# A change to a kernel

A Trainium2 kernel in raw Bass. Each change is traced through the code before it is run; then its result is given, and at the end why.

## The inputs

From the reference program:

~~~python
D_MODEL = 1024
BATCH = 1
SEQ = 1024
DEPTH = 2
DEC_BATCH = 8
DEC_SEQ = 8
PAST_LEN = 1024
PAGE_SIZE = 128
N_EVEN = (DEPTH + 1) // 2
N_ODD = DEPTH // 2
H_A = 8
DH_A = 64
FOX_W = H_A * DH_A
Q_BLOCK = 128
H_B = 8
DH_B = 64
RW_W = H_B * DH_B
R_W = 64
R_A = 64
R_V = 32
R_G = 128
RW_GN_EPS = 64e-5
H_C = 8
DK_C = 128
DV_C = 128
GDN_K = H_C * DK_C
GDN_V = H_C * DV_C
GDN_QKV = 2 * GDN_K + GDN_V
CONV_C = 4
GDN_CHUNK = 64
D_FF = 2816
CONV_F = 3
EPS = 1e-6
FOX_COLS = 4 * FOX_W + H_A
RW_COLS = 3 * RW_W + R_W + R_A + R_G
EV_IN = FOX_COLS + RW_COLS
EV_MIX = FOX_W + RW_W
OD_IN = GDN_QKV + GDN_V + 2 * H_C
kernel_name = 'fox_rwkv7_gdn_convffn_hybrid_step'
F32 = jnp.float32
~~~

The reference program's inputs, by name, type and shape:

~~~text
x_prompt: float32 [1, 1024, 1024]
x_sample: float32 [8, 8, 1024]
cache_fox_k: float32 [1, 80, 128, 8, 64]
cache_fox_v: float32 [1, 80, 128, 8, 64]
cache_fox_logf: float32 [1, 80, 128, 8]
state_rwkv: float32 [1, 8, 8, 64, 64]
state_rwkv_shift: float32 [1, 8, 1792]
state_gdn: float32 [1, 8, 8, 128, 128]
state_gdn_conv: float32 [1, 8, 3, 3072]
state_ffn_conv: float32 [2, 8, 2, 5632]
page_table: int32 [8, 8]
norm_mix: float32 [2, 1024]
norm_ffn: float32 [2, 1024]
norm_out: float32 [1024]
ev_w_in: float32 [1, 1024, 3848]
ev_w_out: float32 [1, 1024, 1024]
fox_b_f: float32 [1, 8]
fox_q_gain: float32 [1, 64]
fox_k_gain: float32 [1, 64]
rw_mu: float32 [1, 1792]
rw_w0: float32 [1, 512]
rw_w2: float32 [1, 64, 512]
rw_a0: float32 [1, 512]
rw_a2: float32 [1, 64, 512]
rw_g2: float32 [1, 128, 512]
rw_k_k: float32 [1, 512]
rw_k_a: float32 [1, 512]
rw_r_k: float32 [1, 8, 64]
rw_ln_w: float32 [1, 512]
rw_ln_b: float32 [1, 512]
rw_v0: float32 [0, 512]
rw_v1: float32 [0, 512, 32]
rw_v2: float32 [0, 32, 512]
od_w_in: float32 [1, 1024, 4112]
od_w_out: float32 [1, 1024, 1024]
gdn_conv_w: float32 [1, 4, 3072]
gdn_A_log: float32 [1, 8]
gdn_dt_bias: float32 [1, 8]
gdn_norm_w: float32 [1, 128]
ffn_w_up: float32 [2, 1024, 5632]
ffn_conv_w: float32 [2, 3, 5632]
ffn_conv_b: float32 [2, 5632]
ffn_w_down: float32 [2, 2816, 1024]
~~~

## The kernel

This version passes the check below. Parts that the changes do not touch are left out, as marked.

~~~python
from contextlib import ExitStack
import concourse.bass as bass
from concourse import mybir
F32 = mybir.dt.float32
F32R = mybir.dt.float32r
I32 = mybir.dt.int32
ACT = mybir.ActivationFunctionType
ALU = mybir.AluOpType
AX = mybir.AxisListType
P = 128
D = 1024
KD = D // P
# ... lines 13 to 19 left out
H, DH = 8, 64
FOX_W = H * DH
FOX_COLS = 4 * FOX_W + H
RW_W = H * DH
R_W, R_A, R_G = 64, 64, 128
RW_COLS = 3 * RW_W + R_W + R_A + R_G
# ... lines 26 to 29 left out
DK = 128
# ... lines 31 to 36 left out
RW_GN_EPS = 64e-5
# ... lines 38 to 62 left out
class Chain:
    def __init__(self, eng, sem, per=0):
        self.eng, self.sem, self.per, self.n, self.base = eng, sem, per, 0, 0
    def turn(self, i):
        self.base, self.n = i * self.per, 0
    def __call__(self, ins):
        self.n += 1
        ins.then_inc(self.sem, 1)
        self.eng.wait_ge(self.sem, self.base + self.n)
    def close(self):
        assert self.n == self.per, (self.n, self.per)
def bc(ap, axis, n):
    shape = list(ap.shape)
    new = ap.unsqueeze(axis)
    shape.insert(axis, n)
    return new.to_broadcast(shape)
# ... lines 79 to 194 left out
def norm(nc, C, name, xT, gain, xh, xl, conv=None):
# ... lines 196 to 204 left out
        (g_in, filled, squared_a, squared_d, summed, meaned, rooted, diagonal, spreads, normed, high, low) = (
            ph.sem(n) for n in ("g_in", "filled", "squared_a", "squared_d", "summed", "meaned", "rooted",
                                "diagonal", "spreads", "normed", "high", "low"))
# ... lines 208 to 276 left out
def project_rows(nc, name, xh, xl, w, cw, n, dst):
    with Phase(nc, name) as ph:
# ... lines 279 to 286 left out
        high, low, summed, evicted, pace = (ph.sem(s) for s in ("high", "low", "summed", "evicted", "pace"))
# ... lines 288 to 362 left out
def project_back(nc, name, srcs, mh, ml, w, xT):
    with Phase(nc, name) as ph:
# ... lines 365 to 370 left out
        high, low, summed, added, pace = (ph.sem(n) for n in ("high", "low", "summed", "added", "pace"))
# ... lines 372 to 433 left out
def turn_conv(nc, C, ph, state, conv_w, conv_b, T1, prev, cw_sb):
# ... lines 435 to 437 left out
    per = 512 // rows
# ... lines 439 to 450 left out
    def tensor(pe):
        pe.wait_ge(got, 16 * (3 if conv_b is not None else 2))
        for f in range(n_tiles):
            at = f // per * 512 + f % per * rows
# ... lines 455 to 457 left out
    def scalar(act):
        act.wait_ge(turned, 1)
        for f0 in range(0, n_tiles, per):
            m = min(per, n_tiles - f0)
            at = f0 // per * 512
# ... lines 463 to 492 left out
def conv_up(nc, C, name, xh, xl, w, taps, cw_sb, prev, tail, dst=None, wd=None, xT=None):
# ... lines 494 to 497 left out
    R = len(slots)
# ... lines 499 to 501 left out
    with Phase(nc, name) as ph:
# ... lines 503 to 507 left out
        cur = ph.sb("cur", [P, 2, nw])
# ... lines 509 to 609 left out
        def _(act):
# ... lines 611 to 614 left out
            def body(i, first):
                for r, (s, half) in enumerate(slots):
# ... lines 617 to 633 left out
                    act.activation(conv[:, b, 0:SEQ], hp[:, b, 0:SEQ], ACT.Identity, bias=bias,
                                   scale=cur[:, b, 0:1])
# ... lines 636 to 700 left out
def fox_prep(nc, C, p, q_gain, k_gain, b_f, qkA, sog, qTs, kTs, lfs, fk, fv, flf):
    A = DH + 2
    N = NT + 1
    with Phase(nc, "fxp") as ph:
# ... lines 705 to 707 left out
        sq = ph.sb("sq", [P, 2, 2 * H * DH])
# ... lines 709 to 857 left out
def fox_prompt(nc, C, qkA, sog, fv, mixT):
    A = DH + 2
    U = 2 * NT
    with Phase(nc, "fx") as ph:
# ... lines 862 to 870 left out
        S = [ph.ps(f"S{b}", [P, 2, 512]) for b in range(2)]
# ... lines 872 to 874 left out
        (v_in, masked, staged, scored, maxed, expd, turned, copied, valued, rinv, gated, o_turned, mixed) = (
            ph.sem(s) for s in ("v_in", "masked", "staged", "scored", "maxed", "expd", "turned", "copied",
                                "valued", "rinv", "gated", "o_turned", "mixed"))
# ... lines 878 to 941 left out
        def _(act):
            act.sem_inc(expd, 2)
            act.sem_inc(mixed, 1)
            def exp(i, u):
                L = (u % NT + 1) * P
                act.wait_ge(maxed, i * U + (u + 1))
                act.activation(pr[:, u % 2, :L], S[u % 2].rearrange("p a b -> p (a b)")[:, :L], ACT.Exp,
                               bias=mx[:, u:u + 1], accum_out=rs[:, u:u + 1]).then_inc(expd, 1)
# ... lines 950 to 966 left out
        def _(dve):
# ... lines 968 to 991 left out
            def finish(i, u):
                hb, qt = divmod(u, NT)
                b = u
                dve.wait_ge(expd, i * U + (u + 3))
# ... lines 996 to 1005 left out
def fox_sample(nc, C, qTs, kTs, lfs, sog, fv, pool_k, pool_v, pool_lf, page_table, mixT):
    HQ = H * TS
    NK = PAST + TS
    with Phase(nc, "fs") as ph:
# ... lines 1010 to 1036 left out
        S = ph.ps("S", [P, 1024])
# ... lines 1038 to 1043 left out
        (table_in, consts, staged, k_turned, k_copied, scored, l_turned, scanned, shifted, expd, p_turned,
         p_copied, valued, masked, o_turned, reduced, gate_turned) = (ph.sem(s) for s in (
             "table_in", "consts", "staged", "k_turned", "k_copied", "scored", "l_turned", "scanned", "shifted",
             "expd", "p_turned", "p_copied", "valued", "masked", "o_turned", "reduced", "gate_turned"))
        dve_step, pace = ph.sem("dve_step"), ph.sem("pace")
# ... lines 1049 to 1082 left out
        def _(pe):
# ... lines 1084 to 1090 left out
            def body(i, b, j):
# ... lines 1092 to 1099 left out
                pe.wait_ge(shifted, i + 1)
# ... lines 1101 to 1116 left out
                pe.wait_ge(expd, i + 1)
# ... lines 1118 to 1128 left out
                pe.wait_ge(masked, i + 1)
# ... lines 1130 to 1136 left out
        def _(act):
            act.wait_ge(gate_turned, 1)
            act.copy(sgT[:], psK[0][:, :, :NS]).then_inc(k_copied, 2)
            def body(i, b, j):
# ... lines 1141 to 1144 left out
                act.wait_ge(shifted, i + 2)
                act.activation(pr[:], st[:], ACT.Exp, bias=mx[:], accum_out=rs[:]).then_inc(expd, 1)
# ... lines 1147 to 1152 left out
        def _(dve):
            dve.sem_inc(scanned, 1)
            dve.sem_inc(shifted, 1)
# ... lines 1156 to 1168 left out
            dve.tensor_scalar(causal[:], causal[:], 1.0, -NEG, ALU.subtract, ALU.mult).then_inc(consts, 1)
            dve.wait_ge(consts, 7)
            def body(i, b, j):
# ... lines 1172 to 1189 left out
                dve.tensor_reduce(mx[:], st[:], AX.X, ALU.max, negate=True).then_inc(shifted, 1)
                dve.wait_ge(expd, i + 1)
                step(dve.reciprocal(ri[:], rs[:]))
                dve.wait_ge(valued, i + 3)
                dve.scalar_tensor_tensor(om[:], O[:HQ, :], ri[:], headmask.rearrange("p h d -> p (h d)"),
                                         ALU.mult, ALU.mult).then_inc(masked, 1)
# ... lines 1196 to 1201 left out
            dve.wait_ge(dve_step, NB * step.per)
            dve.tensor_tensor(mixT[:, 0:4, SEQ:], red[:], sgT[:], ALU.mult)
GROUP = 4
def inverse_buffers(ph, T):
    return {n: [ph.sb(f"{n}{g}", [T, GROUP, T]) for g in range(2)] for n in ("NL", "X", "XT", "PX")}
# ... lines 1207 to 1213 left out
def inverse_pool(pool, C, I, s, NT_, T, levels, i, pace):
    for l in range(levels):
        for g in range(2):
            n = 2 * l + g
            if l:
                pool.wait_ge(s["p_done"], i * (2 * levels) + (n - 1))
            if l == 1:
# ... lines 1221 to 1227 stand in the diff
        return mm
    def half_heads(ps, lhsT, rhs, l, second):
        for h in range(GROUP):
            mm = pe.matmul(half_columns(ps[:T, h * P:h * P + T], l, second, T), lhsT[:, h, :],
                           half_columns(rhs[:, h, :], l, second, T), start=True, stop=True)
        return mm
    for l in range(levels):
        for g in range(2):
            n = 2 * l + g
            bank = 3 * g
            pe.wait_ge(s["n_level"], i * (2 * levels) + (n + 1))
            if l:
                pe.wait_ge(s["x_added"], i * (2 * levels) + (n - 1))
            ident = C["ident"][:T, :T]
            heads(PS[:, bank], I["NL"][g], lambda h: ident if l == 0 else I["X"][g][:, h, :])\
                .then_inc(s["p_done"], 1)
        for g in range(2):
            if l == 0:
                continue
            n = 2 * l + g
            bank = 3 * g
            pe.wait_ge(s["p_copied"], i * (2 * (levels - 1)) + (n - 1))
# ... lines 1250 to 1255 stand in the diff
            n = 2 * l + g
# ... lines 1257 to 1263 stand in the diff
    for l in range(levels):
        for g in range(2):
            n = 2 * l + g
            X, XT = I["X"][g], I["XT"][g]
            if l == 0:
                dve.wait_ge(s["p_done"], i * (2 * levels) + (n + 1))
                dve.tensor_tensor(X[:], bank(3 * g), ident, ALU.add)
                dve.tensor_tensor(XT[:], I["NL"][g][:], ident, ALU.add).then_inc(s["x_added"], 1)
            else:
                dve.wait_ge(s["x_done"], i * (2 * (levels - 1)) + (n - 1))
                if l < levels - 1:
                    x = half_columns(X[:], l, 0, T)
# ... lines 1276 to 1281 stand in the diff
        s = ph.sem("made")
        block = ph.block()
        @block.gpsimd
        def _(pool):
            step = Chain(pool, s)
# ... lines 1287 to 1293 left out
            for l in range(7):
                step(pool.tensor_tensor(C["join"][:, l, :], blocks[:, l + 1, :], blocks[:, l, :], ALU.subtract))
def rwkv_weights(ph):
    R = {n: ph.sb(n, [P, RW_W]) for n in ("k_k", "k_a", "r_k", "ln_w", "ln_b", "g2")}
    R["mu"] = ph.sb("mu", [P, RW_COLS])
    R["wa0"] = ph.sb("wa0", [P, 2, RW_W])
    R["wa2"] = ph.sb("wa2", [P, 2, RW_W])
    return R
def rwkv(nc, C, sample, R, prw, state_in, shift_in, W, mixT, state_out, shift_out):
    T = NS if sample else P
    NSEQ = NB if sample else 1
    levels = 3 if sample else 7
# ... lines 1306 to 1308 left out
    with Phase(nc, "rs" if sample else "rw") as ph:
        cur = ph.sb("cur", [T, RW_COLS])
        pm = ph.sb("prv", [T, 2 * NB * P if sample else RW_COLS])
        prv, mu = pm[:, :RW_COLS], R["mu"][:T]
        raw = cur if sample else ph.sb("raw", [T, RW_COLS])
        rk = prv[:, 0:RW_W] if sample else ph.sb("rk", [T, RW_W])
        par = {n: R[n][:T] for n in ("k_k", "k_a", "r_k", "ln_w", "ln_b")}
        wa0, wa2, g2 = R["wa0"][:T], R["wa2"], R["g2"]
# ... lines 1317 to 1319 left out
        lowT = ph.sb("lowT", [P, 2, T])
        za = ph.sb("za", [T, 2, RW_W])
        g = ph.sb("g", [T, RW_W])
        gp = ph.sb("gp", [T, RW_W])
        e0, e1, e2 = (ph.sb(n, [T, RW_W]) for n in ("e0", "e1", "e2"))
        kk, sq, kf, bb = (ph.sb(n, [T, RW_W]) for n in ("kk", "sq", "kf", "bb"))
        at, rt = e0, e1
        bt, kt = (ph.sb(n, [T, RW_W]) for n in ("bt", "kt"))
        s8, m8, r8, bon = (ph.sb(n, [T, H]) for n in ("s8", "m8", "r8", "bon"))
# ... lines 1329 to 1332 left out
        u0, u = (ph.sb(n, [T, RW_W]) for n in ("u0", "u"))
        S = ph.sb("S", [P, NSEQ, PR, P])
        S0 = None if sample else ph.sb("S0", [P, PR, P])
        pre = ph.sb("pre", [P, NSEQ, PR, P])
        y = ph.sb("y", [T, RW_W])
        if sample:
            sT = ph.sb("sT", [P, PR, 2, T])
            ux = pm.rearrange("p (n b c) -> p n b c", n=2, b=NB)
        I = inverse_buffers(ph, T)
        PS = ph.ps("PS", [P, 8, 512])
# ... lines 1343 to 1349 stand in the diff
        block = ph.block()
        ident = C["ident"]
        def tiles(eng, body):
# ... lines 1353 to 1359 left out
        def heads(ap):
            return ap.rearrange("p (h d) -> p h d", h=H)
        @block.sync
        def _(sp):
            def load(i):
                sp.dma_start(raw[:], prw[bass.ds(i * P + (tok0 + 1), T), :]).then_inc(s["rows_in"], 16)
                sp.dma_start(prv[:], prw[bass.ds(i * P + tok0, T), :]).then_inc(s["rows_in"], 16)
            load(0)
            if not sample:
                sp.dma_start(mu[:], W["mu"].partition_broadcast(T)).then_inc(s["par_in"], 16)
                for n in ("k_k", "k_a", "r_k"):
                    sp.dma_start(par[n][:], W[n].partition_broadcast(T)).then_inc(s["par_in"], 16)
            sp.wait_ge(s["setup"], 1 if sample else 2)
            if not sample:
                sp.dma_start(wa2[0:R_W, 0, :], W["w2"]).then_inc(s["par_in"], 16)
                sp.dma_start(wa2[R_W:, 1, :], W["a2"]).then_inc(s["par_in"], 16)
# ... lines 1376 to 1382 left out
            if sample:
                sp.wait_ge(s["rows_in"], 32)
                sp.dma_start(prv[0:T:TS, :], shift_in).then_inc(s["rows_in"], 16)
            else:
                with sp.Fori(0, NT - 1) as i:
                    sp.wait_ge(s["shifted"], i + 1)
# ... lines 1389 to 1398 left out
        def _(pool):
# ... lines 1400 to 1405 left out
            if not sample:
                made(pool.memset(wa2[:], 0.0))
# ... lines 1408 to 1414 left out
            made(pool.tensor_tensor(mask[:, 0, :], tri[:T, :T], ident[:T, :T], ALU.subtract))
# ... lines 1416 to 1418 left out
            else:
                made(pool.tensor_copy(cols[:, 0:1], C["tri"][:, 63:64]))
                made(pool.tensor_tensor(cols[:, 1:2], C["ones"][:, 0:1], cols[:, 0:1], ALU.subtract))
                made(pool.memset(cols[:, 2:8], 0.0))
# ... lines 1423 to 1429 stand in the diff
                pool.wait_ge(s["differed"], i + 1)
                pool.tensor_tensor(prv[:], prv[:], mu[:], ALU.mult).then_inc(s["mixed_in"], 1)
            def body(i, last):
                step.turn(i)
                pool.wait_ge(s["squared"], i + 1)
                pool.tensor_tensor(r8[:], m8[:], C["half"][:T, :H], ALU.pow).then_inc(s["kk_rooted"], 1)
                pool.wait_ge(s["tilded"], i + 1)
                step(pool.tensor_tensor(rk[:], cur[:, 0:RW_W], kf[:], ALU.mult))
                pool.tensor_tensor(rk[:], rk[:], par["r_k"][:], ALU.mult).then_inc(s["rk_done"], 1)
                if not last:
# ... lines 1440 to 1445 stand in the diff
            mix(0)
            if not sample:
# ... lines 1448 to 1451 left out
        def _(act):
            act.sem_inc(s["tile_done"], 1)
            if not sample:
                act.dma_start(wa0[:, 0, :], W["w0"].partition_broadcast(T)).then_inc(s["par_in"], 16)
                act.dma_start(wa0[:, 1, :], W["a0"].partition_broadcast(T)).then_inc(s["par_in"], 16)
                act.dma_start(g2[:], W["g2"]).then_inc(s["par_in"], 16)
                for n in ("ln_w", "ln_b"):
                    act.dma_start(par[n][:], W[n].partition_broadcast(T)).then_inc(s["par_in"], 16)
            if sample:
                for b in range(NB):
# ... lines 1462 to 1481 stand in the diff
                for n in range(2):
                    ins = act.copy(arT[:, :, n, :], pairs(PS[:, 4 + n, :])[:, :, :T])
                ins.then_inc(s["ar_copied"], 1)
                if sample:
                    act.wait_ge(s["s_turned"], 1)
                    act.copy(sT[:], PS[:, 3, :].rearrange("p (m a t) -> p m a t", m=PR, a=2)).then_inc(s["s0_done"], 1)
                act.wait_ge(s["u0_sum"], i + 1)
                act.copy(u0[:], PS[:T, 6, :]).then_inc(s["u0_done"], 1)
# ... lines 1490 to 1495 stand in the diff
            for b in range(NSEQ):
                act.wait_ge(s["st_turned"], (NB if sample else 0) + b + 1)
                act.copy(pre[:, b], pairs(PS[:, b % 2, :])).then_inc(s["st_copied"], 1)
        @block.tensor
        def _(pe):
# ... lines 1501 to 1511 left out
            def body(i):
                pe.wait_ge(s["gate_in"], i + 1)
                pe.sem_inc(pace, 1)
                for n in range(2):
                    mm = pe.transpose(PS[:, 6, n * T:(n + 1) * T], cur[:, 3 * RW_W + n * P:3 * RW_W + (n + 1) * P],
                                      ident[:T, :T])
# ... lines 1518 to 1524 stand in the diff
                for m in range(PR):
                    mm = pe.matmul(PS[:, 7, m * 8:(m + 1) * 8], gp[:, m * P:(m + 1) * P], cols[:], start=True,
# ... lines 1527 to 1532 stand in the diff
                        mm = pe.transpose(PS[:, 4 + n, m * P:m * P + T], t[:, m * P:(m + 1) * P], ident[:T, :T])
                mm.then_inc(s["turned"], 1)
                pe.wait_ge(s["ar_copied"], i + 1)
                pe.wait_ge(s["bk_copied"], i + 1)
                if sample:
# ... lines 1538 to 1542 left out
                    mm.then_inc(s["s_turned"], 1)
                    pe.wait_ge(s["s0_done"], 1)
# ... lines 1545 to 1553 left out
                pe.wait_ge(s["masked"], i * 4 + 4)
                pe.wait_ge(s["s0_done"], i + 1)
                def with_state(bank, n):
                    for m in range(PR):
                        c = slice(m * P, (m + 1) * P)
                        if sample:
                            pe.matmul(PS[:T, bank, c], sT[:, m, n, :], ident[:], start=True, stop=False)
                        else:
                            pe.matmul(PS[:T, bank, c], arT[:, m, n, :], S0[:, m, :], start=True, stop=False)
                        for h in (2 * m, 2 * m + 1):
                            hc = slice(h * DH, (h + 1) * DH)
                            if n:
                                pe.matmul(PS[:T, bank, hc], LB[:, h, 1, :], u[:, hc], start=False, stop=False)
                            mm = pe.matmul(PS[:T, bank, hc], LK[:, h, n, :],
# ... lines 1568 to 1575 stand in the diff
                    hc = slice(h * DH, (h + 1) * DH)
                    mm = pe.matmul(PS[:T, 7, hc], I["XT"][h // GROUP][:, h % GROUP, :], u0[:, hc], start=True,
                                   stop=True)
                mm.then_inc(s["u_sum"], 1)
                pe.wait_ge(s["u_done"], i + 1)
                if sample:
                    with_state(6, 1).then_inc(s["ys_sum"], 1)
                    for m in range(PR):
                        pe.wait_ge(s["spread"], m + 1)
                        for half in range(2):
                            for n, t in enumerate((bt, kt)):
# ... lines 1587 to 1589 left out
                        mm.then_inc(s["ys_sum"], 1)
                else:
                    with_state(6, 1)
                    for m in range(PR):
                        c = slice(m * P, (m + 1) * P)
                        pe.matmul(PS[:, 0, c], bt[:, c], u[:, c], start=True, stop=False)
                        mm = pe.matmul(PS[:, 0, c], kt[:, c], cur[:, 2 * RW_W + m * P:2 * RW_W + (m + 1) * P],
                                       start=False, stop=True)
                    mm.then_inc(s["ys_sum"], 1)
                pe.wait_ge(s["y_done"], i + 1)
# ... lines 1600 to 1602 left out
                mm.then_inc(s["y_turned"], 1)
            tiles(pe, body)
            pe.wait_ge(s["state_done"], 2 * NB if sample else NT)
            for b in range(NSEQ):
                if b >= 2:
                    pe.wait_ge(s["st_copied"], b - 1)
                for m in range(PR):
                    mm = pe.transpose(PS[:, b % 2, m * P:(m + 1) * P], S[:, b, m, :], ident[:])
# ... lines 1611 to 1617 stand in the diff
            k_, r_, v_ = cur[:, RW_W:2 * RW_W], cur[:, 0:RW_W], cur[:, 2 * RW_W:3 * RW_W]
            def body(i):
# ... lines 1620 to 1626 stand in the diff
                step(dve.tensor_reduce(s8[:], heads(sq[:]), AX.X, ALU.add))
                dve.tensor_scalar(m8[:], s8[:], 1e-6, None, ALU.add).then_inc(s["squared"], 1)
                dve.wait_ge(s["tanhd"], i + 1)
                gd = cur[:, 3 * RW_W + R_W + R_A:]
# ... lines 1631 to 1654 stand in the diff
                dve.wait_ge(s["rk_done"], i + 1)
                step(dve.tensor_reduce(bon[:], heads(rk[:]), AX.X, ALU.add))
                for n in range(4):
# ... lines 1658 to 1662 left out
                    keep = bc(bc(mask.rearrange("p a t -> p (a t)"), 1, 2), 1, 2)
                    dve.copy_predicated(dst, keep.bitcast(I32), src[:, :, :, :2 * T]).then_inc(s["masked"], 1)
                inverse_dve(dve, C, I, inv, PS, T, levels, i)
# ... lines 1666 to 1682 stand in the diff
                        ins = dve.tensor_tensor(S[rows, 0, :, rows], pairs(PS[:, 0, :])[rows, :, rows],
                                                S0[rows, :, rows], ALU.add)
# ... lines 1685 to 1691 stand in the diff
                        if m:
                            dve.wait_ge(s["ys_sum"], m + 1)
                        c = slice(m * P, (m + 1) * P)
                        dve.tensor_tensor(ux[:, 0], bc(u[:, c], 1, NB), seg, ALU.mult)
                        dve.tensor_tensor(ux[:, 1], bc(v_[:, c], 1, NB), seg, ALU.mult).then_inc(s["spread"], 1)
                        dve.wait_ge(s["ys_sum"], m + 2)
                        for q in range(2):
                            rows = slice(q * DH, (q + 1) * DH)
                            src = PS[:, 0:2, :].rearrange("p a (b c) -> p (a b) c", c=P)
                            ins = dve.tensor_tensor(S[rows, :, m, rows], src[rows, :, rows], S[rows, :, m, rows],
                                                    ALU.add)
                        step(ins)
# ... lines 1704 to 1710 stand in the diff
    with Phase(nc, "gg") as ph:
        ba = ph.sb("ba", [P, NT + 1, 2 * H])
        ab = ph.sb("ab", [P, 2, H])
        x, e, l, eb = (ph.sb(n, [P, NT + 1, H]) for n in ("x", "e", "l", "eb"))
        rows_in, loaded, exps, ready, negged = (ph.sem(n) for n in ("rows_in", "loaded", "exps", "ready", "negged"))
        step_sem, zeroed = ph.sem("step"), ph.sem("zeroed")
        block = ph.block()
        cols = slice(GDN_W, GDN_W + 2 * H)
# ... lines 1719 to 1729 left out
        def _(act):
            act.wait_ge(rows_in, 64)
            act.activation(ab[:, 0, :], ab[:, 0, :], ACT.Exp)
            act.activation(eb[:], ba[:, :, 0:H], ACT.Exp, scale=-1.0).then_inc(exps, 1)
            act.wait_ge(negged, 1)
            act.activation(e[:], e[:], ACT.Exp).then_inc(exps, 1)
# ... lines 1736 to 1738 left out
        def _(dve):
            step = Chain(dve, step_sem)
# ... lines 1741 to 1749 left out
def gdn(nc, C, sample, qkv, zba, beta, gate, norm_w, state_in, mixT, state_out):
    T = NS if sample else P
    NSEQ = NB if sample else 1
    levels = 3 if sample else 7
    tok0 = SEQ if sample else 0
    tile0 = NT if sample else 0
    with Phase(nc, "gs" if sample else "gd") as ph:
# ... lines 1757 to 1763 left out
        gt, bt = ph.sb("gt", [T, H]), ph.sb("bt", [T, H])
# ... lines 1765 to 1770 left out
        sq = ph.sb("sq", [T, 2 * H, DK])
        s16, m16, r16 = (ph.sb(n, [T, 2 * H]) for n in ("s16", "m16", "r16"))
        qn, kn, kb, ke, vb, u0, y0, w = (ph.sb(n, [T, H, DK]) for n in ("qn", "kn", "kb", "ke", "vb", "u0", "y0", "w"))
# ... lines 1774 to 1778 left out
        S = ph.sb("S", [P, NSEQ, H, DK])
# ... lines 1780 to 1782 left out
        I = inverse_buffers(ph, T)
        PS = ph.ps("PS", [P, 8, 512])
        inv = inverse_sems(ph)
# ... lines 1786 to 1790 left out
        dve_step, pool_step, pace, pool_pace = (ph.sem(n) for n in ("dve_step", "pool_step", "pace", "pool_pace"))
# ... lines 1792 to 1799 left out
        def two_banks(a, rows=T):
            return PS[:rows, a:a + 2, :].rearrange("p c (h d) -> p (c h) d", d=P)
# ... lines 1802 to 1825 left out
        def _(pool):
# ... lines 1827 to 1835 left out
            def body(i):
# ... lines 1837 to 1839 left out
                pool.tensor_copy(gb[:], bc(gt[:], 2, T)).then_inc(s["spread_g"], 1)
                for c in range(2):
                    pool.wait_ge(s["diffed"], i * 2 + (c + 1))
                    pool.tensor_tensor(gam[:, 4 * c:4 * c + 4, :], gam[:, 4 * c:4 * c + 4, :],
                                       bc(mneg[:], 1, GROUP), ALU.add).then_inc(s["d_masked"], 1)
# ... lines 1845 to 1847 left out
                pool.tensor_tensor(kb[:], kn[:], bc(bt[:], 2, DK), ALU.mult).then_inc(s["scaled"], 1)
# ... lines 1849 to 1853 left out
                pool.wait_ge(s["masked"], i * 2 + 2)
                inverse_pool(pool, C, I, inv, LA[:, :, 0, :], T, levels, i, pool_pace)
                pool.wait_ge(s["qs_sum"], i + 1)
                pool.tensor_tensor(S[:], S[:], bc(etot[:], 3, DK), ALU.mult).then_inc(s["s_scaled"], 1)
# ... lines 1858 to 1860 left out
                pool.tensor_tensor(r16[:, 0:H], m16[:, 0:H], C["half"][:T, :H], ALU.pow).then_inc(s["y_rooted"], 1)
            tiles(pool, body)
        @block.scalar
        def _(act):
            act.sem_inc(s["tile_done"], 1)
            def body(i):
                act.wait_ge(s["z_in"], i * 16 + 16)
                act.activation(zt[:], z[:], ACT.Tanh, scale=0.5).then_inc(s["z_tanh"], 1)
                act.wait_ge(s["g_copied"], i + 1)
# ... lines 1870 to 1879 left out
                for n in range(3):
                    act.wait_ge(s["t_turned"], i * 3 + (n + 1))
                    dst = kT[:] if n == 0 else kqT[:, :, n - 1, :]
                    act.copy(dst, two_banks(2 * n, P)[:, :, :T]).then_inc(s["t_copied"], 1)
                if sample:
                    act.wait_ge(s["st_prod"], 1)
                    act.copy(sT.rearrange("p h a t -> p h (a t)"), two_banks(6, P)).then_inc(s["st_copied"], 1)
                inverse_act(act, I, inv, PS, T, levels, i)
                act.wait_ge(s["w_sum"], i + 1)
                act.copy(w[:], two_banks(6)).then_inc(s["w_done"], 1)
                act.wait_ge(s["y_turned"], i + 1)
# ... lines 1891 to 1894 left out
        def _(pe):
            if sample:
                pe.wait_ge(s["s_in"], 16 * NB)
            def body(i):
# ... lines 1899 to 1941 left out
                def state_product(n):
                    for h in range(H):
                        o = PS[:T, 6 + h // 4, (h % 4) * P:(h % 4 + 1) * P]
                        if sample:
                            mm = pe.matmul(o, sT[:, h, n, :], ident[:], start=True, stop=True)
# ... lines 1947 to 1957 stand in the diff
                for h in range(H):
                    mm = pe.matmul(PS[:T, 6 + h // 4, (h % 4) * P:(h % 4 + 1) * P],
                                   I["XT"][h // GROUP][:, h % GROUP, :], u0[:, h, :], start=True, stop=True)
# ... lines 1961 to 1979 left out
                pe.wait_ge(s["y_done"], i + 1)
# ... lines 1981 to 1983 left out
                mm.then_inc(s["y_turned"], 1)
            tiles(pe, body)
        @block.vector
        def _(dve):
# ... lines 1988 to 1994 left out
            def body(i):
# ... lines 1996 to 2006 left out
                dve.tensor_copy(Gs[:], PS[:T, 7, 0:H]).then_inc(s["g_copied"], 1)
# ... lines 2008 to 2010 left out
                for c in range(2):
                    dve.wait_ge(s["rows_g"], i * 2 + (c + 1))
                    dve.tensor_tensor(gam[:, 4 * c:4 * c + 4, :],
                                      PS[:T, 6 + c, :].rearrange("p (h t) -> p h t", h=GROUP)[:, :, :T],
                                      bc(Gs[:, 4 * c:4 * c + 4], 2, T), ALU.subtract).then_inc(s["diffed"], 1)
# ... lines 2016 to 2018 left out
                dve.tensor_tensor(qn[:], rows[:, 0:H, :], bc(r16[:, 0:H], 2, DK), ALU.mult)
                dve.tensor_tensor(kn[:], rows[:, H:2 * H, :], bc(r16[:, H:], 2, DK), ALU.mult).then_inc(s["normed"], 1)
                step(dve.tensor_tensor(vb[:], rows[:, 2 * H:, :], bc(bt[:], 2, DK), ALU.mult))
                dve.sem_inc(s["v_done"], 1)
                dve.wait_ge(s["gam_done"], i + 1)
                for gr in range(2):
                    dve.wait_ge(s["gram"], i * 2 + (gr + 1))
# ... lines 2026 to 2039 stand in the diff
                if sample:
                    seg = bc(C["blk"][:T, 0:T:TS], 2, DK)
                    for h in range(H):
                        step(dve.tensor_tensor(ux[:], bc(w[:, h, :], 1, NB), seg, ALU.mult))
                        dve.sem_inc(s["ux_done"], 1)
                        dve.wait_ge(s["s_sum"], h + 1)
                        ins = dve.tensor_tensor(S[:, :, h, :], two_banks(2, P), S[:, :, h, :], ALU.add)
                    ins.then_inc(s["state_done"], 1)
                else:
                    dve.wait_ge(s["s_sum"], i + 1)
                    dve.tensor_tensor(S[:, 0], two_banks(2, P), S[:, 0], ALU.add).then_inc(s["state_done"], 1)
                dve.wait_ge(s["ysq_done"], i + 1)
                step(dve.tensor_reduce(s16[:, 0:H], ysq, AX.X, ALU.add))
                dve.tensor_scalar(m16[:, 0:H], s16[:, 0:H], 1.0 / DK, EPS, ALU.mult, ALU.add).then_inc(s["ym_done"], 1)
                dve.wait_ge(s["y_rooted"], i + 1)
                step(dve.tensor_tensor(y, y, bc(r16[:, 0:H], 2, DK), ALU.mult))
                step(dve.tensor_tensor(y, y, bc(gain[:], 1, H), ALU.mult))
                dve.wait_ge(s["z_done"], i + 1)
                dve.tensor_tensor(y, y, zt.rearrange("p (h d) -> p h d", h=H), ALU.mult).then_inc(s["y_done"], 1)
                step.close()
            tiles(dve, body)
def trunk(nc, I, O, scratch):
# ... lines 2062 to 2064 left out
    with Phase(nc, "trunk") as top:
        C = {k: top.sb(k, [P, P]) for k in ("ident", "ones", "tri", "half", "blk", "blk_low", "blk_tri")}
# ... lines 2067 to 2079 left out
        with Phase(nc, "even_mix") as ph:
# ... lines 2081 to 2095 left out
            with Phase(nc, "rwt") as rp:
                R = rwkv_weights(rp)
# ... lines 2098 to 2159 left out
def kernel(**inputs):
# ... lines 2161 to 2170 left out
    I = {n: nc.dram_tensor("in_" + n, arrays[n].shape, mybir.dt.from_np(arrays[n].dtype), kind="ExternalInput").ap()
# ... lines 2172 to 2186 left out
~~~

## The check

Each version is built for the chip and then run in the instruction-level simulator with its race detector on. The run must end, and the outputs must be finite and agree with the reference within bounds. A version can fail by a data race, a semaphore race, a deadlock, NaN or inf, wrong values, a read of memory that it has not written, or a refusal by the build. The simulator fills memory that was never written with NaN and refuses most reads of bytes that still belong to an earlier tile.

## Change 1, to the kernel above

~~~diff
--- before.py
+++ after.py
@@ -1221,7 +1221,7 @@
                 pool.wait_ge(s["x_added"], i * (2 * levels) + (n - 1))
             pool.tensor_tensor(I["NL"][g][:], NT_[:, g * GROUP:(g + 1) * GROUP, :],
                                bc(C["join"][:T, l, :T], 1, GROUP), ALU.mult).then_inc(s["n_level"], 1)
-def inverse_pe(pe, C, I, s, PS, T, levels, i):
+def inverse_pe(pe, C, I, s, PS, T, levels, i, between):
     def heads(ps, lhsT, rhs):
         for h in range(GROUP):
             mm = pe.matmul(ps[:T, h * P:h * P + T], lhsT[:, h, :], rhs(h), start=True, stop=True)
@@ -1250,6 +1250,7 @@
             if l < levels - 1:
                 half_heads(PS[:, bank + 1], I["XT"][g], I["PX"][g], l, 0)
             half_heads(PS[:, bank + 2], I["PX"][g], I["XT"][g], l, 1).then_inc(s["x_done"], 1)
+        between(l)
 def inverse_act(act, I, s, PS, T, levels, i):
     for l in range(1, levels):
         for g in range(2):
@@ -1257,7 +1258,7 @@
             act.wait_ge(s["p_done"], i * (2 * levels) + (n + 1))
             act.copy(I["PX"][g][:], PS[:T, 3 * g, :].rearrange("p (h t) -> p h t", h=GROUP)[:, :, :T])\
                 .then_inc(s["p_copied"], 1)
-def inverse_dve(dve, C, I, s, PS, T, levels, i):
+def inverse_dve(dve, C, I, s, PS, T, levels, i, between=None):
     ident = bc(C["ident"][:T, :T], 1, GROUP)
     def bank(n):
         return PS[:T, n, :].rearrange("p (h t) -> p h t", h=GROUP)[:, :, :T]
@@ -1276,6 +1277,8 @@
                     dve.tensor_tensor(x, half_columns(bank(3 * g + 1), l, 0, T), x, ALU.add)
                 x = half_columns(XT[:], l, 1, T)
                 dve.tensor_tensor(x, half_columns(bank(3 * g + 2), l, 1, T), x, ALU.add).then_inc(s["x_added"], 1)
+        if between:
+            between(l)
 def build_join(nc, C):
     with Phase(nc, "join") as ph:
         blocks = ph.sb("blocks", [P, 8, P])
@@ -1343,7 +1346,7 @@
         inv = inverse_sems(ph)
         names = ("par_in pre_in setup rows_in differed mixed_in shifted tanhd gate_in low_turned low_copied lowrank za_done "
                  "zt_done g_copied logw_done summed gp_done expd squared kk_rooted tilded turned ar_copied bk_copied gram "
-                 "masked s0_done u0_sum u0_done u_sum u_done ys_sum s_turned rk_done y_read vr_done y_rooted yn_done y_done y_turned "
+                 "masked s0_done u0_sum u0_done u_sum u_done ys_sum s_turned rk_done centred y_squared vr_done y_rooted vg_done low_shifted y_done y_turned "
                  "tile_done spread state_done st_turned st_copied out").split()
         s = {n: ph.sem(n) for n in names}
         dve_step, pool_step, pace, dve_pace = (ph.sem(n) for n in ("dve_step", "pool_step", "pace", "dve_pace"))
@@ -1423,7 +1426,7 @@
                 made(pool.tensor_tensor(cen[:], C["tri"][:], C["tri"][:, 63:64].to_broadcast([P, P]), ALU.subtract))
             if not sample:
                 pool.wait_ge(s["par_in"], 16 * 11)
-            step = Chain(pool, pool_step, per=1)
+            step = Chain(pool, pool_step, per=3)
             def mix(i):
                 pool.wait_ge(s["rows_in"], i * 32 + (48 if sample else 32))
                 pool.tensor_tensor(prv[:], prv[:], raw[:], ALU.subtract).then_inc(s["differed"], 1)
@@ -1440,6 +1443,11 @@
                     mix(i + 1)
                 pool.wait_ge(s["masked"], i * 4 + 4)
                 inverse_pool(pool, C, I, inv, LB[:, :, 0, :], T, levels, i, pace)
+                pool.wait_ge(s["g_copied"], i + 1)
+                pool.tensor_tensor(gp[:], g[:], par["ln_w"][:], ALU.mult)
+                step(pool.tensor_tensor(heads(kk[:]), heads(cur[:, 2 * RW_W:3 * RW_W]), bc(bon[:], 2, DH), ALU.mult))
+                step(pool.tensor_tensor(kk[:], kk[:], par["ln_b"][:], ALU.add))
+                pool.tensor_tensor(kk[:], kk[:], g[:], ALU.mult).then_inc(s["vg_done"], 1)
                 pool.wait_ge(s["vr_done"], i + 1)
                 pool.tensor_tensor(r8[:], m8[:], C["half"][:T, :H], ALU.pow).then_inc(s["y_rooted"], 1)
                 step.close()
@@ -1462,20 +1470,21 @@
                     act.wait_ge(s["st_turned"], b + 1)
                     act.copy(S[:, b], pairs(PS[:, b % 2, :])).then_inc(s["state_done"], 1)
             def body(i):
-                act.wait_ge(s["shifted"], i + 1)
+                act.wait_ge(s["low_shifted"], i + 1)
                 act.activation(cur[:, 3 * RW_W:3 * RW_W + R_W], cur[:, 3 * RW_W:3 * RW_W + R_W], ACT.Tanh)
                 act.activation(cur[:, 3 * RW_W + R_W + R_A:], cur[:, 3 * RW_W + R_W + R_A:], ACT.Tanh, scale=0.5)\
                     .then_inc(s["tanhd"], 1)
                 act.wait_ge(s["low_turned"], i + 1)
                 act.copy(lowT[:], PS[:, 6, :2 * T].rearrange("p (a t) -> p a t", a=2)).then_inc(s["low_copied"], 1)
-                act.wait_ge(s["lowrank"], i + 1)
+                for n in range(2):
+                    act.wait_ge(s["za_done"], i * 2 + (n + 1))
+                    act.activation(za[:, n, :], za[:, n, :], ACT.Tanh, scale=0.5).then_inc(s["zt_done"], 1)
+                act.wait_ge(s["lowrank"], i * 3 + 3)
                 act.copy(g[:], PS[:T, 2, :]).then_inc(s["g_copied"], 1)
-                act.wait_ge(s["za_done"], i + 1)
-                act.activation(za[:], za[:], ACT.Tanh, scale=0.5).then_inc(s["zt_done"], 1)
                 act.wait_ge(s["gp_done"], i + 1)
-                act.activation(e1[:], PS[:T, 3, :], ACT.Exp)
-                act.activation(e2[:], PS[:T, 3, :], ACT.Exp, scale=-1.0)
-                act.activation(e0[:], gp[:], ACT.Exp)
+                act.activation(e1[:], PS[:T, 3, :], ACT.Exp).then_inc(s["expd"], 1)
+                act.activation(e2[:], PS[:T, 3, :], ACT.Exp, scale=-1.0).then_inc(s["expd"], 1)
+                act.activation(e0[:], gp[:], ACT.Exp).then_inc(s["expd"], 1)
                 act.activation(ecm[:], PS[:, 7, :PR * 8].rearrange("p (m c) -> p m c", m=PR), ACT.Exp)\
                     .then_inc(s["expd"], 1)
                 act.wait_ge(s["turned"], i + 1)
@@ -1490,6 +1499,8 @@
                 inverse_act(act, I, inv, PS, T, levels, i)
                 act.wait_ge(s["u_sum"], i + 1)
                 act.copy(u[:], PS[:T, 7, :]).then_inc(s["u_done"], 1)
+                act.wait_ge(s["centred"], i + 1)
+                act.activation(sq[:], y[:], ACT.Square).then_inc(s["y_squared"], 1)
                 act.wait_ge(s["y_turned"], i + 1)
                 act.copy(mixT[:, :, bass.ds(i * P + tok0, T)], pairs(PS[:, 2, :])[:, :, :T]).then_inc(s["tile_done"], 1)
             tiles(act, body)
@@ -1518,7 +1529,8 @@
                 mm.then_inc(s["low_turned"], 1)
                 pe.wait_ge(s["low_copied"], i + 1)
                 for n in range(2):
-                    pe.matmul(PS[:T, n, :], lowT[:, 0, :], wa2[:, n, :], start=True, stop=True)
+                    pe.matmul(PS[:T, n, :], lowT[:, 0, :], wa2[:, n, :], start=True, stop=True)\
+                        .then_inc(s["lowrank"], 1)
                 pe.matmul(PS[:T, 2, :], lowT[:, 1, :], g2[:], start=True, stop=True).then_inc(s["lowrank"], 1)
                 pe.wait_ge(s["logw_done"], i + 1)
                 pe.matmul(PS[:T, 3, :], cen[:], gp[:], start=True, stop=True)
@@ -1527,6 +1539,7 @@
                                    stop=True)
                 mm.then_inc(s["summed"], 1)
                 pe.wait_ge(s["tilded"], i + 1)
+                pe.wait_ge(s["expd"], i * 4 + 4)
                 pe.sem_inc(pace, 1)
                 for n, t in enumerate((at, rt, bt, kt)):
                     for m in range(PR):
@@ -1568,8 +1581,10 @@
                                            cur[:, 2 * RW_W + h * DH:2 * RW_W + (h + 1) * DH], start=False,
                                            stop=(h % 2 == 1))
                     return mm
-                with_state(6, 0).then_inc(s["u0_sum"], 1)
-                inverse_pe(pe, C, I, inv, PS, T, levels, i)
+                def between(l):
+                    if l == 0:
+                        with_state(6, 0).then_inc(s["u0_sum"], 1)
+                inverse_pe(pe, C, I, inv, PS, T, levels, i, between)
                 pe.wait_ge(s["u0_done"], i + 1)
                 pe.wait_ge(inv["x_added"], i * (2 * levels) + 2 * levels)
                 for h in range(H):
@@ -1611,7 +1626,7 @@
                 mm.then_inc(s["st_turned"], 1)
         @block.vector
         def _(dve):
-            step = Chain(dve, dve_step, per=23 if sample else 21)
+            step = Chain(dve, dve_step, per=18 if sample else 16)
             if not sample:
                 dve.wait_ge(s["par_in"], 16 * 11)
             dve.wait_ge(s["setup"], 7 if sample else 11)
@@ -1620,7 +1635,10 @@
                 step.turn(i)
                 dve.wait_ge(s["mixed_in"], i + 1)
                 dve.wait_ge(s["tile_done"], i + 1)
-                dve.tensor_tensor(cur[:], prv[:], raw[:], ALU.add).then_inc(s["shifted"], 1)
+                low = slice(3 * RW_W, RW_COLS)
+                dve.tensor_tensor(cur[:, low], prv[:, low], raw[:, low], ALU.add).then_inc(s["low_shifted"], 1)
+                rkv = slice(0, 3 * RW_W)
+                dve.tensor_tensor(cur[:, rkv], prv[:, rkv], raw[:, rkv], ALU.add).then_inc(s["shifted"], 1)
                 dve.wait_ge(s["shifted"], i + 1)
                 step(dve.tensor_tensor(kk[:], k_, par["k_k"][:], ALU.mult))
                 step(dve.tensor_tensor(sq[:], kk[:], kk[:], ALU.mult))
@@ -1631,24 +1649,29 @@
                 dve.tensor_scalar(gd, gd, 0.5, 0.5, ALU.mult, ALU.add).then_inc(s["gate_in"], 1)
                 dve.wait_ge(s["kk_rooted"], i + 1)
                 step(dve.tensor_tensor(heads(kk[:]), heads(kk[:]), bc(r8[:], 2, DH), ALU.mult))
-                dve.wait_ge(s["lowrank"], i + 1)
-                dve.tensor_tensor(za[:], PS[:T, 0:2, :], wa0[:], ALU.add).then_inc(s["za_done"], 1)
-                dve.wait_ge(s["zt_done"], i + 1)
+                for n in range(2):
+                    dve.wait_ge(s["lowrank"], i * 3 + (n + 1))
+                    dve.tensor_tensor(za[:, n, :], PS[:T, n, :], wa0[:, n, :], ALU.add).then_inc(s["za_done"], 1)
+                dve.wait_ge(s["zt_done"], i * 2 + 1)
                 dve.tensor_scalar(gp[:], za[:, 0, :], 0.5 * RW_DECAY, 0.5 * RW_DECAY, ALU.mult, ALU.add)\
                     .then_inc(s["logw_done"], 1)
+                dve.wait_ge(s["zt_done"], i * 2 + 2)
                 step(dve.tensor_scalar(za[:, 1, :], za[:, 1, :], 0.5, 0.5, ALU.mult, ALU.add))
                 step(dve.scalar_tensor_tensor(kf[:], za[:, 1, :], 1.0, par["k_a"][:], ALU.subtract, ALU.mult))
                 step(dve.scalar_tensor_tensor(kf[:], kf[:], 1.0, k_, ALU.add, ALU.mult))
                 step(dve.tensor_tensor(bb[:], kk[:], za[:, 1, :], ALU.mult))
                 dve.wait_ge(s["summed"], i + 1)
                 dve.tensor_tensor(gp[:], PS[:T, 3, :], gp[:], ALU.subtract).then_inc(s["gp_done"], 1)
-                dve.wait_ge(s["expd"], i + 1)
+                dve.wait_ge(s["expd"], i * 4 + 1)
+                dve.tensor_tensor(rt[:], r_, e1[:], ALU.mult)
+                dve.wait_ge(s["expd"], i * 4 + 2)
+                dve.tensor_tensor(bt[:], bb[:], e2[:], ALU.mult)
+                dve.tensor_tensor(kt[:], kf[:], e2[:], ALU.mult)
+                dve.wait_ge(s["expd"], i * 4 + 3)
+                dve.scalar_tensor_tensor(at[:], kk[:], -1.0, e0[:], ALU.mult, ALU.mult).then_inc(s["tilded"], 1)
+                dve.wait_ge(s["expd"], i * 4 + 4)
                 if not sample:
                     dve.tensor_tensor(S0[:], S[:, 0], bc(ecm[:, :, 0], 2, P), ALU.mult).then_inc(s["s0_done"], 1)
-                dve.tensor_tensor(rt[:], r_, e1[:], ALU.mult)
-                dve.scalar_tensor_tensor(at[:], kk[:], -1.0, e0[:], ALU.mult, ALU.mult)
-                dve.tensor_tensor(bt[:], bb[:], e2[:], ALU.mult)
-                dve.tensor_tensor(kt[:], kf[:], e2[:], ALU.mult).then_inc(s["tilded"], 1)
                 dve.wait_ge(s["turned"], i + 1)
                 dve.tensor_copy(bT[:], pairs(PS[:, 6, :])[:, :, :T])
                 dve.tensor_copy(kT[:], pairs(PS[:, 7, :])[:, :, :T]).then_inc(s["bk_copied"], 1)
@@ -1666,17 +1689,7 @@
                 dve.wait_ge(s["ys_sum"], i + 1)
                 step(dve.tensor_reduce(s8[:], heads(PS[:T, 6, :]), AX.X, ALU.add))
                 step(dve.tensor_scalar(s8[:], s8[:], -1.0 / DH, None, ALU.mult))
-                step(dve.tensor_tensor(heads(y[:]), heads(PS[:T, 6, :]), bc(s8[:], 2, DH), ALU.add))
-                step(dve.tensor_tensor(sq[:], y[:], y[:], ALU.mult))
-                step(dve.tensor_reduce(s8[:], heads(sq[:]), AX.X, ALU.add))
-                dve.tensor_scalar(m8[:], s8[:], 1.0 / DH, RW_GN_EPS, ALU.mult, ALU.add).then_inc(s["vr_done"], 1)
-                step(dve.tensor_tensor(heads(sq[:]), heads(v_), bc(bon[:], 2, DH), ALU.mult))
-                dve.wait_ge(s["y_rooted"], i + 1)
-                step(dve.tensor_tensor(heads(y[:]), heads(y[:]), bc(r8[:], 2, DH), ALU.mult))
-                step(dve.tensor_tensor(y[:], y[:], par["ln_w"][:], ALU.mult))
-                step(dve.tensor_tensor(y[:], y[:], par["ln_b"][:], ALU.add))
-                step(dve.tensor_tensor(y[:], y[:], sq[:], ALU.add))
-                dve.wait_ge(s["g_copied"], i + 1)
+                dve.tensor_tensor(heads(y[:]), heads(PS[:T, 6, :]), bc(s8[:], 2, DH), ALU.add).then_inc(s["centred"], 1)
                 if not sample:
                     for q in range(2):
                         rows = slice(q * DH, (q + 1) * DH)
@@ -1685,7 +1698,6 @@
                     step(ins)
                     step(dve.tensor_tensor(S[:, 0], S[:, 0], bc(ecm[:, :, 1], 2, P), ALU.mult))
                     dve.sem_inc(s["state_done"], 1)
-                    dve.tensor_tensor(y[:], y[:], g[:], ALU.mult).then_inc(s["y_done"], 1)
                 else:
                     seg = bc(cols[:], 2, P)
                     for m in range(PR):
@@ -1704,7 +1716,14 @@
                     for m in range(PR):
                         ins = dve.tensor_tensor(S[:, :, m, :], S[:, :, m, :], bc(ecm[:, m, :], 2, P), ALU.mult)
                     ins.then_inc(s["state_done"], NB)
-                    dve.tensor_tensor(y[:], y[:], g[:], ALU.mult).then_inc(s["y_done"], 1)
+                dve.wait_ge(s["y_squared"], i + 1)
+                step(dve.tensor_reduce(s8[:], heads(sq[:]), AX.X, ALU.add))
+                dve.tensor_scalar(m8[:], s8[:], 1.0 / DH, RW_GN_EPS, ALU.mult, ALU.add).then_inc(s["vr_done"], 1)
+                dve.wait_ge(s["y_rooted"], i + 1)
+                step(dve.tensor_tensor(heads(y[:]), heads(y[:]), bc(r8[:], 2, DH), ALU.mult))
+                dve.wait_ge(s["vg_done"], i + 1)
+                step(dve.tensor_tensor(y[:], y[:], gp[:], ALU.mult))
+                dve.tensor_tensor(y[:], y[:], kk[:], ALU.add).then_inc(s["y_done"], 1)
                 step.close()
             tiles(dve, body)
 def gdn_gates(nc, C, zba, A_log, dt_bias, beta, gate):
@@ -1947,11 +1966,14 @@
                         else:
                             mm = pe.matmul(o, kqT[:, h, n, :], S[:, 0, h, :], start=True, stop=True)
                     return mm
-                state_product(0).then_inc(s["ks_sum"], 1)
-                pe.wait_ge(s["ks_done"], i + 1)
-                state_product(1).then_inc(s["qs_sum"], 1)
+                def between(l):
+                    if l == 0:
+                        state_product(0).then_inc(s["ks_sum"], 1)
+                    elif l == 1:
+                        pe.wait_ge(s["ks_done"], i + 1)
+                        state_product(1).then_inc(s["qs_sum"], 1)
                 pe.wait_ge(s["masked"], i * 2 + 2)
-                inverse_pe(pe, C, I, inv, PS, T, levels, i)
+                inverse_pe(pe, C, I, inv, PS, T, levels, i, between)
                 pe.wait_ge(s["u0_done"], i + 1)
                 pe.wait_ge(inv["x_added"], i * (2 * levels) + 2 * levels)
                 pe.wait_ge(s["qs_done"], i + 1)
@@ -2026,14 +2048,17 @@
                     src = PS[:T, 4 * gr:4 * gr + 2, :].rearrange("p c (m x) -> p (c m) x", m=2)[:, :, :2 * T]
                     dve.tensor_tensor(LA[:, 4 * gr:4 * gr + 4], src.rearrange("p h (a t) -> p h a t", a=2),
                                       bc(gam[:, 4 * gr:4 * gr + 4, :], 2, 2), ALU.mult).then_inc(s["masked"], 1)
-                dve.wait_ge(s["ks_sum"], i + 1)
                 eG = bc(eg[:, 0, :], 2, DK)
-                dve.tensor_tensor(u0[:], two_banks(6), eG, ALU.mult).then_inc(s["ks_done"], 1)
-                dve.wait_ge(s["ks_done"], i + 1)
-                dve.tensor_tensor(u0[:], u0[:], vb[:], ALU.subtract).then_inc(s["u0_done"], 1)
-                dve.wait_ge(s["qs_sum"], i + 1)
-                dve.tensor_tensor(y0[:], two_banks(6), eG, ALU.mult).then_inc(s["qs_done"], 1)
-                inverse_dve(dve, C, I, inv, PS, T, levels, i)
+                def between(l):
+                    if l == 0:
+                        dve.wait_ge(s["ks_sum"], i + 1)
+                        dve.tensor_tensor(u0[:], two_banks(6), eG, ALU.mult).then_inc(s["ks_done"], 1)
+                        dve.wait_ge(s["ks_done"], i + 1)
+                        dve.tensor_tensor(u0[:], u0[:], vb[:], ALU.subtract).then_inc(s["u0_done"], 1)
+                    elif l == 1:
+                        dve.wait_ge(s["qs_sum"], i + 1)
+                        dve.tensor_tensor(y0[:], two_banks(6), eG, ALU.mult).then_inc(s["qs_done"], 1)
+                inverse_dve(dve, C, I, inv, PS, T, levels, i, between)
                 dve.wait_ge(s["o_sum"], i + 1)
                 dve.tensor_tensor(y, two_banks(0), y0[:], ALU.add).then_inc(s["o_done"], 1)
                 dve.wait_ge(s["s_scaled"], i + 1)
~~~

### Trace

1. Inventory, in the diff's order.
- `inverse_pe` gains `between` and calls it after each level `l`. `inverse_dve` gains an optional `between`.
- rwkv semaphores: `y_read`, `yn_done` go; `centred`, `y_squared`, `vg_done`, `low_shifted` come.
- rwkv Pool: `per` 1 to 3; new writes of `gp` and `kk` after `inverse_pool`.
- rwkv Activation: waits `low_shifted`; `za` tanh in two halves before the `g` copy; `expd` counts four a tile; Square of `y` into `sq`.
- rwkv PE: `lowrank` three a tile; a wait on `expd`; the u0 product into bank 6 moves behind level 0.
- rwkv Vector: `per` 21/23 to 16/18; `cur` add split; `za` split; tilde products reordered; output tail shortened and moved behind the state update.
- gdn PE and Vector: the ks and qs products (banks 6, 7) and `u0`, `y0` move into levels 0 and 1.

2. Chain counts. The Vector tail had eight steps after the two on `s8`: y centre, sq, reduce, v*bon, y*r8, y*ln_w, y*ln_b, y+sq. It now has three: reduce, y*r8, y*gp. 21-5=16 and 23-5=18, both matching. Pool had one step (`rk`) and gains two on `kk`: 3. `close()` asserts hold.

3. The `cur` split. Columns 1536..1791 are written with `low_shifted`, 0..1535 with `shifted`. Activation's tanh touches 1536..1599 and 1664..1791, all inside the low part, while Vector writes 0..1535: disjoint. Does the reload of `raw`/`prv` start too early? `sp.wait_ge(s["shifted"], i + 1)` sits on the second add; Vector is strict FIFO, so the first has ended. `k_` is read after the wait on `shifted`. In sample, `raw = cur` and the adds are elementwise in place. Closed.

4. `lowrank` and `za`. PE issues banks 0, 1, 2 with counts 3i+1, 3i+2, 3i+3; MATMULs complete in program order, as the Trainium skill's TensorE page states. For i=0, Vector reads bank 0 at 1 and bank 1 at 2 while PE writes the next bank: no shared bank. `za_done` 2i+1, 2i+2 feed Activation; `zt_done` 2i+1 frees `za[:,0]` for `gp`, 2i+2 frees `za[:,1]`. For i=7 the values are 15 and 16, lowrank 24. Activation now waits `za_done` before the `g` copy; the waits set directly before Vector's `za` adds are for PE, and PE waits for neither before bank 2. No cycle. Bank 2 is read by the late `g` copy; PE's later writes there follow `ar_copied`, which Activation raises afterwards.

5. `expd`. Each of the four activations increments, all from one engine: e1 at 4i+1, e2 at 4i+2, e0 at 4i+3, ecm at 4i+4. `rt` aliases e1 and is overwritten after 4i+1, `at` aliases e0 after 4i+3, `bt`/`kt` need e2 at 4i+2. Can `tilded` now precede the end of the ecm read of bank 7, into which PE transposes `kt`? It can, but `pe.wait_ge(s["expd"], i * 4 + 4)` stands before the transposes. `S0` reads `ecm` after Vector's own 4i+4 wait, and raises `s0_done` behind it. The four products feed nothing to each other, and `tilded` on the last covers the FIFO before it.

6. The u0 product. PE has waited `masked` 4i+4 and `s0_done` i+1 before. The inverse uses banks 3g, 3g+1, 3g+2, so 0..5; bank 6 is separate. Does Activation block? It waits `u0_sum` before `inverse_act`, whose first work is level 1. Level 0 on PE needs only `n_level`, raised by Pool, whose level 0 has no wait on `p_done`. So p_done at 1, 2, then `u0_sum`, then Activation proceeds to level 1. Vector's level 0 needs only `p_done`. No cycle. `with_state(6, 1)` rewrites bank 6 after `u0_done` and `u_done`.

7. Pool's new block.
- `gp`: earlier readers are PE's `cen` and `cols` products, Vector's subtraction and Activation's e0. Vector passed `expd` 4i+4 before raising `masked` 4i+4, which Pool waits on; Vector had also passed `summed`. Closed.
- `kk`: last read by `at`, before `tilded`. Closed by Pool's `tilded` wait.
- `bon`: stepped before the first `masked` increment. `g`: `g_copied` i+1 is waited on.
- `ln_w`, `ln_b`: the 11 loads are 4 on sync, then 2 on sync, 5 on Activation; Pool waits 16*11. In sample the `R` buffers persist.
- All operands are SBUF, legal for GpSimd. The two `kk` dependencies are closed by `step`. `gp` and `kk` share no bytes.
Does `vg_done`, on the last product, cover the `gp` write? Each core works its own 16 partitions in order and completion needs all cores, so the earlier `gp` work has ended on each.

8. Next tile against step 7. Vector's tile i+1 rewrites `cur`, `kk`, `bon` and `gp` only after its `vg_done` wait. Activation rewrites `g` after `y_turned`, which follows `y_done`, which follows `vg_done`. `mix(i + 1)` touches `prv`, `raw` and `mu` only.

9. `centred` and Square. Vector writes `y` and raises `centred`; Activation reads `y`, writes `sq`, raises `y_squared`; Vector reduces `sq` after that wait. Old uses of `sq` precede on Vector. `y` is next rewritten behind `y_squared`. The state update between reads bank 0, `S`, `u` and `v_`, none of them rewritten. Pool finishes `vg_done` without `vr_done`, then serves `y_rooted`. The chain u_done, ys_sum, centred, y_squared, vr_done, y_rooted, y_done, y_turned runs one way. `m8` and `r8` handoffs keep their waits.

10. Values: before, (y*r*w + b + v*bon)*g. After, y*r*(g*w) + (v*bon + b)*g. Equal up to rounding.

11. gdn. PE level 0 raises p_done, then writes banks 6/7 for ks; the inverse is on 0..5. Vector finishes level 0, waits `ks_sum`, writes `u0`, raises `ks_done`. At level 1 PE needs x_added from Vector's level 0, raised before `between(0)`. After its level 1 matmuls PE waits `ks_done` and writes qs; Vector raises level 1 x_added before waiting `qs_sum`, so nothing circles. Sample has 3 levels, prompt 7: both reach l=1. Pool scales `S` after its whole inverse and after `qs_sum`; PE's level 2 needs nothing from that scaling. The later `XT` product into 6/7 waits `qs_done`. Does the read of `u0` in the subtraction have its wait? `dve.wait_ge(s["ks_done"], i + 1)` is kept.

12. Remaining limits: names grow by two; `y_read` and `yn_done` appear in no printed use, while some rwkv lines are left out. No buffer is added. The rwkv call of `inverse_dve` takes the default `None`, and both `inverse_pe` calls pass `between`.

13. No fault was met. The riskiest new access is Pool's overwrite of `gp` and `kk`, closed by `pool.wait_ge(s["masked"], i * 4 + 4)` on one side and `dve.wait_ge(s["vg_done"], i + 1)` on the other. The next is bank 7, closed by PE's `expd` wait. The forecast is a pass.

Verdict before the run: it passes the check (chance of passing: 90 in 100).

### Result

The version passed the check.

## Why change 1 passed

A near version failed with a data race:

~~~text
RaceCondition: Single-core race (core 0)
WRITE(rs_prv) without proper synchronization with prior op WRITE(rs_prv) which is Pool instruction #325, but this WRITE is only synchronized with Pool instructions through #324.
Prior Instruction I-5151 :  PL TensorTensor wait:S[rs_g_copied]>=1 out=[dt.float32@rs_prv_set:[[2048, 64], [1, 512]]] in=[dt.float32@rs_g_set:[[512, 64], [1, 512]], dt.float32@rwt_ln_w_set:[[512, 64], [1, 512]]] op=AluOpType.mult 
Current Instruction I-5614 : DVE TensorTensor out=[dt.float32@rs_prv_set:[[2048, 64], [1, 1024]]] in=[dt.float32@rs_u_set:[[512, 64], [0, 8], [1, 128]], dt.float32@rs_cols_set:[[8, 64], [1, 8], [0, 128]]] op=AluOpType.mult 
~~~

From that version to this one:

~~~diff
--- before.py
+++ after.py
@@ -1445,5 +1445,5 @@
                 inverse_pool(pool, C, I, inv, LB[:, :, 0, :], T, levels, i, pace)
                 pool.wait_ge(s["g_copied"], i + 1)
-                pool.tensor_tensor(rk[:], g[:], par["ln_w"][:], ALU.mult)
+                pool.tensor_tensor(gp[:], g[:], par["ln_w"][:], ALU.mult)
                 step(pool.tensor_tensor(heads(kk[:]), heads(cur[:, 2 * RW_W:3 * RW_W]), bc(bon[:], 2, DH), ALU.mult))
                 step(pool.tensor_tensor(kk[:], kk[:], par["ln_b"][:], ALU.add))
@@ -1723,5 +1723,5 @@
                 step(dve.tensor_tensor(heads(y[:]), heads(y[:]), bc(r8[:], 2, DH), ALU.mult))
                 dve.wait_ge(s["vg_done"], i + 1)
-                step(dve.tensor_tensor(y[:], y[:], rk[:], ALU.mult))
+                step(dve.tensor_tensor(y[:], y[:], gp[:], ALU.mult))
                 dve.tensor_tensor(y[:], y[:], kk[:], ALU.add).then_inc(s["y_done"], 1)
                 step.close()
~~~

The easiest place to break was the scratch for `g*ln_w` in the sample phase. There `rk = prv[:, 0:RW_W] if sample`, and `ux = pm.rearrange(...)` covers the same tile: 2 * 8 * 128 = 2048 elements a partition. Pool writes the product after its inverse work and a wait on `g_copied`. Vector's state update writes `ux[:, 0]` and `ux[:, 1]` before it reaches `dve.wait_ge(s["vg_done"], i + 1)`. Nothing printed orders the two writes.

The near version put the product in `rk`. Its message names that pair: Pool I-5151, 512 elements of `rs_prv` from `rs_g` and `rwt_ln_w`, and Vector I-5614, 1024 elements of `rs_prv` from `rs_u` and `rs_cols`. Vector was synchronized only through Pool #324, and the write is #325. The code also shows `ux` covering `rk` before `y*rk` reads it.

The passing line is `pool.tensor_tensor(gp[:], g[:], par["ln_w"][:], ALU.mult)`: `gp` is its own `ph.sb` tile. Its earlier readers are finished by the `masked` wait, since Vector passed `summed` and `expd` first; Vector's only later use follows `vg_done`. The older `rk` product in the `prv` tile is ordered before `ux` by `dve.wait_ge(s["rk_done"], i + 1)`. The rule, from code and message: a write through one view of a tile and another engine's access through a view that overlaps it must be ordered.

On a chip. No chip run of this version is shown, and a pass in the simulator leaves that open.

The trace in hindsight. The forecast was right. Step 7 decided it: the `masked` wait before Pool overwrites `gp` and `kk`, with `vg_done` before Vector reads them.

Step 9 is false where it says the state update "reads bank 0, `S`, `u` and `v_`, none of them rewritten". In sample it reads banks 0 and 1 (`PS[:, 0:2, :]`), writes `ux` over the `prv` tile, and rewrites `S` itself. That omitted write is the one the near version collided with, so the trace never tested the new scratch against `ux`.

Step 12 on `y_read` and `yn_done` rested partly on left-out lines; the pass raises no fault there.

To carry over. When a change moves scratch work to another engine and lets other work run before the wait on its result, list every view of the scratch's tile, per phase variant, and check that each write through another view is ordered.
